# A change to a kernel

A Trainium2 kernel in raw Bass for eight cores. Each change is traced through the code before it is run; then its result is given, and at the end why.

## The inputs

From the reference program:

~~~python
D_MODEL = 1024
BATCH = 4
SEQ = 4096
DEPTH = 4
DEC_BATCH = 8
DEC_SEQ = 32
PAST_LEN = 1024
CHUNK = 64
N_MIXERS = 2
N_SGU_LAYERS = (DEPTH + 1) // 2
N_CONV_LAYERS = DEPTH // 2
SGU_CHUNK = 128
SGU_HEADS = 4
D_SGU_FFN = 6 * D_MODEL
D_SGU = D_SGU_FFN // 2
SGU_HEAD_DIM = D_SGU // SGU_HEADS
CONV_WIDTH = 31
CONV_STATE = CONV_WIDTH - 1
D_FF = -(-8 * D_MODEL // (3 * 256)) * 256
RMS_EPS = 1e-6
LN_EPS = 1e-5
kernel_name = "streaming_gmlp_conformer_conv_hybrid"
def setup_inputs(seed: int = 0) -> dict:
    key = jax.random.key(seed)
    ks = jax.random.split(key, 32)
    f32 = jnp.float32
    def nrm(k, shape, scale):
        return jax.random.normal(k, shape, f32) * scale
    def gain(k, shape):
        return 1.0 + 0.02 * jax.random.normal(k, shape, f32)
    return {
        "x_prompt": nrm(ks[0], (BATCH, SEQ, D_MODEL), 1.0),
        "x_sample": nrm(ks[1], (DEC_BATCH, DEC_SEQ, D_MODEL), 1.0),
        "state_conv": nrm(ks[2], (N_CONV_LAYERS, DEC_BATCH, CONV_STATE, D_MODEL), 0.5),
        "norm_mix_g": gain(ks[3], (DEPTH, D_MODEL)),
        "norm_ffn_g": gain(ks[4], (DEPTH, D_MODEL)),
        "norm_final_g": gain(ks[5], (D_MODEL,)),
        "sgu_w_in": nrm(ks[6], (N_SGU_LAYERS, D_MODEL, D_SGU_FFN), D_MODEL ** -0.5),
        "sgu_b_in": nrm(ks[7], (N_SGU_LAYERS, D_SGU_FFN), 0.02),
        "sgu_ln_g": gain(ks[8], (N_SGU_LAYERS, D_SGU)),
        "sgu_ln_b": nrm(ks[9], (N_SGU_LAYERS, D_SGU), 0.02),
        "sgu_w_s": nrm(ks[10], (N_SGU_LAYERS, SGU_HEADS, SGU_CHUNK, SGU_CHUNK), 0.5 * SGU_CHUNK ** -0.5),
        "sgu_b_s": gain(ks[11], (N_SGU_LAYERS, SGU_HEADS, SGU_CHUNK)),
        "sgu_w_out": nrm(ks[12], (N_SGU_LAYERS, D_SGU, D_MODEL), D_SGU ** -0.5),
        "sgu_b_out": nrm(ks[13], (N_SGU_LAYERS, D_MODEL), 0.02),
        "conv_w_pw1": nrm(ks[14], (N_CONV_LAYERS, D_MODEL, 2 * D_MODEL), D_MODEL ** -0.5),
        "conv_b_pw1": nrm(ks[15], (N_CONV_LAYERS, 2 * D_MODEL), 0.02),
        "conv_w_dw": nrm(ks[16], (N_CONV_LAYERS, CONV_WIDTH, D_MODEL), CONV_WIDTH ** -0.5),
        "conv_b_dw": nrm(ks[17], (N_CONV_LAYERS, D_MODEL), 0.02),
        "conv_ln_g": gain(ks[18], (N_CONV_LAYERS, D_MODEL)),
        "conv_ln_b": nrm(ks[19], (N_CONV_LAYERS, D_MODEL), 0.02),
        "conv_w_pw2": nrm(ks[20], (N_CONV_LAYERS, D_MODEL, D_MODEL), D_MODEL ** -0.5),
        "conv_b_pw2": nrm(ks[21], (N_CONV_LAYERS, D_MODEL), 0.02),
        "ffn_w_gate": nrm(ks[22], (DEPTH, D_MODEL, D_FF), D_MODEL ** -0.5),
        "ffn_w_up": nrm(ks[23], (DEPTH, D_MODEL, D_FF), D_MODEL ** -0.5),
        "ffn_w_down": nrm(ks[24], (DEPTH, D_FF, D_MODEL), D_FF ** -0.5),
    }
~~~

## The kernel

This version passes the check below. Parts that the changes do not touch are left out, as marked.

~~~python
import numpy as np
from contextlib import ExitStack
import concourse.bass as bass
import concourse.mybir as mybir
from concourse.bass_utils import run_bass_kernel_spmd
F32 = mybir.dt.float32
BF16 = mybir.dt.bfloat16
AF = mybir.ActivationFunctionType
ALU = mybir.AluOpType
NCORES = 8
D = 1024
KC = 8
# ... lines 13 to 35 left out
PP_COLS = _off
class Nothing:
    def then_inc(self, sem, n):
        return self
# ... lines 40 to 59 left out
    def wait_ge(self, sem, value):
        if self.raw is not None and self.seen.get(sem.name, 0) < value:
            self.seen[sem.name] = value
            self.raw.wait_ge(sem, value)
# ... lines 64 to 69 left out
    def tick(self, key):
        self.n += self.step
        self.value[key] = self.n
        return self.sem, self.step
    def at(self, key):
        return self.sem, self.value.get(key, 0)
    def last(self):
        return self.sem, self.n
def build_program():
    nc = bass.Bass("TRN2", target_bir_lowering=False)
    def din(name, shape):
        return nc.dram_tensor(name, list(shape), F32, kind="ExternalInput").ap()
    def dout(name, shape):
        return nc.dram_tensor(name, list(shape), F32, kind="ExternalOutput").ap()
# ... lines 84 to 86 left out
    pp_d = din("pp", [128, PP_COLS])
    mask_d = din("mask", [128, 128])
    same_d = din("same", [128, 128])
# ... lines 90 to 105 left out
    with ExitStack() as es:
        def sb(name, shape, dt):
            return es.enter_context(nc.sbuf_tensor(name, list(shape), dt))
        xA = sb("xA", [128, KC, 1152], F32)
        hA = sb("hA", [128, KC, 1152], BF16)
        BIG = sb("BIG", [128, 30720], BF16)
        AUX = sb("AUX", [128, 15872], BF16)
        RING = sb("RING", [128, NSLOT, SLOT], BF16)
        SQ = sb("SQ", [128, 2, KC, 384], BF16)
        FT = sb("FT", [128, 6, 384], F32)
        WSF = sb("WSF", [128, 4, 128], F32)
# ... lines 117 to 119 left out
        SAME = sb("SAME", [128, 128], BF16)
        WT = sb("WT", [128, 32 * 36], BF16)
        ONES = sb("ONES", [128, 128], BF16)
        PPS = sb("PPS", [128, PP_COLS], F32)
# ... lines 124 to 127 left out
        SC = sb("SC", [128, 4, 10], F32)
        EPS = sb("EPS", [128, 2], F32)
        FLAG = sb("FLAG", [128, 1], F32)
        ps = es.enter_context(nc.psum_tensor("ps", [128, 8, 512], F32))
        VS = SQ[:].rearrange("p a k n -> p (a k n)")[:, 0:2 * DSGU].bitcast(F32)
        VN = BIG[:, 0:10 * DSGU].rearrange("p (c n) -> p c n", n=DSGU)
        A_ = BIG[:, 0:22 * 1152].rearrange("p (c n) -> p c n", n=1152)
        GST = [BIG[:, 30720 - KC * 4 * n:30720].rearrange("p (c r n) -> p c r n", c=KC, r=4) for n in NT]
        GSTA = [BIG[:, 30720 - KC * 4 * n:30720].rearrange("p (c n) -> p c n", n=n) for n in NT]
        XT = [BIG[:, 0:KC * 4 * n].rearrange("p (c g n) -> p c g n", c=KC, g=4) for n in NT]
        CB16 = [BIG[:, 0:KC * 4 * NT[i]].rearrange("p (c n) -> p c n", c=KC)[:, :, 0:4 * NO[i]] for i in range(2)]
# ... lines 139 to 147 stand in the diff
        VT = AUX[:, 0:3 * 1024].bitcast(F32).rearrange("p (c n) -> p c n", n=512)
        GB = FT[:, 0:3, :].rearrange("p a n -> p (a n)")[:, 0:1024].rearrange("p (c n) -> p c n", n=512)
        RSB = WSF[:].rearrange("p h i -> p (h i)")
        CO = AUX[:, 0:4480].bitcast(F32).rearrange("p (b g n) -> p b g n", b=2, g=4)
        TW = AUX[:, 4480:4480 + NTW * 1152].rearrange("p (b d m) -> p b d m", b=NTW, d=9)
        CST = AUX[:, 14880:14880 + 2 * KC * 62].bitcast(F32).rearrange("p (c n) -> p c n", n=62)
        WTG = WT[:].rearrange("p (g d x q) -> p g d x q", g=32, d=9, x=1)
        SAMEB = SAME[:].rearrange("p (x c q) -> p x c q", x=1, q=4)
        def squares_of(kc):
            return SQL[:, kc] if kc < 5 else SQE[:, kc - 5]
        def pcol(name, idx):
            o = PP_LAYOUT[name] + idx
            return PPS[:, o:o + 1]
        def count(name, step=1):
            return Count(nc, es, name, step)
        c_mm = count("mm_done")
        c_sq = count("squares")
        c_ln = count("log_ms")
        c_rstd = count("rstd")
# ... lines 167 to 173 left out
        c_lna = count("ln_scalars_act")
        c_hc = count("conv_h")
        c_cst = count("constants")
# ... lines 177 to 194 left out
        c_lnd = count("ln_scalars_dve")
        c_lns = count("ln_sub")
        c_lnm = count("ln_mul")
        d_const = [count("d_const%d" % i, 16) for i in range(5)]
        d_x = {(tt, a): count("d_x%d_%d" % (tt, a), 16) for tt in range(3) for a in range(2)}
        d_y = {(tt, a): count("d_y%d_%d" % (tt, a), 16) for tt in range(3) for a in range(2)}
# ... lines 201 to 219 left out
        def bank(key):
            return group_no[key] % 8
# ... lines 222 to 263 left out
        def v_order(l, chunks):
            out = []
            first = 2 if l == 0 else 0
# ... lines 267 to 272 left out
        def next_site(site):
            kind, layer = site
# ... lines 275 to 277 left out
        def conv_cols(st, tt):
            first = ([0, 64, 160], [0, 96, 192])[st]
            return first[tt], (first + [NO[st]])[tt + 1] - first[tt]
# ... lines 281 to 286 left out
        LN_MEAN, LN_RSTD = (0, 1, 4), (2, 3, 5)
        def wait_x(e, st, site, m, tt):
            kind, layer = site
# ... lines 290 to 293 left out
            else:
                e.wait_ge(*d_x[tt, m // 4].at(st))
        def wait_bank(e, key):
            g = len(group_no)
            group_no[key] = g
            if g - 8 in freed_by:
                e.wait_ge(*freed_by[g - 8])
            return g % 8
        def free_bank(key, where):
            freed_by[group_no[key]] = where
# ... lines 304 to 310 left out
        def pe_stats(e, st, site, tiles, tt):
            c0, n = tiles[tt]
            key = ("norm", st, site, tt)
            b = wait_bank(e, key)
            for kc in range(KC):
                e.wait_ge(*c_sq.at((st, site, tt, kc)))
                mm = e.matmul(ps[:, b, 0:n], lhsT=ONES[:, :], rhs=SQ[:, tt % 2, kc, 0:n],
                              start=(kc == 0), stop=(kc == KC - 1))
            mm.then_inc(*c_mm.tick(key))
# ... lines 320 to 372 left out
        def pe_mix(e, st, l, dc, tiles, chunks):
            hd = dc // 6
            for tt, (c0, n) in enumerate(tiles):
                key = ("mix", st, l, dc, tt)
                b = wait_bank(e, key)
                for off, ci, rows, i0, w in mix_parts(st, c0, n):
                    e.wait_ge(*c_vn.at((st, l, ci)))
# ... lines 380 to 395 left out
        def pe_conv(e, st, layer, tiles_c1, tiles):
            l = layer // 2
            site = ("m", layer)
            for m2 in range(4):
                for tt, (c0, n) in enumerate(tiles_c1):
                    for j in range(2):
                        m = m2 * 2 + j
                        if m == 1 and tt == 0:
                            pe_stats(e, st, site, tiles_c1, 2)
                        for half in range(2):
# ... lines 406 to 409 left out
                            for kc in range(KC):
                                e.wait_ge(*c_h.at((st, site, tt, kc)))
                                mm = e.matmul(ps[:, b, 0:n], lhsT=w[:, kc, j * 128:(j + 1) * 128],
                                              rhs=hA[:, kc, c0:c0 + n], start=(kc == 0), stop=(kc == KC - 1))
                            mm.then_inc(*c_mm.tick(key))
            for gi in range(32):
# ... lines 416 to 420 left out
                for d in range(9):
                    mm = e.matmul(ps[:, b, 0:NO[st]], lhsT=TW[:, gi % NTW, d, :],
                                  rhs=XT[st][:, kc, g, d:d + NO[st]], start=(d == 0), stop=(d == 8))
                mm.then_inc(*c_mm.tick(key))
            ln_banks = {(tt, q): wait_bank(e, ("ln", st, l, tt, q)) for tt in range(3) for q in range(2)}
            for kc in range(KC):
                for tt in range(3):
# ... lines 428 to 441 stand in the diff
            w = ring_view(s, 0, 8, 512)
            off = (m % 4) * 128
            e.wait_ge(*c_hc.at((st, l, kc, tt)))
            mm = e.matmul(ps[:, b, 0:n], lhsT=w[:, kc, off:off + 128], rhs=hA[:, kc, c0:c0 + n],
                          start=(kc == 0), stop=(kc == KC - 1))
            if kc == KC - 1:
                mm.then_inc(*c_mm.tick(key))
        def pe_ln(e, st, l, tt, q, kc, b):
            t0, k = conv_cols(st, tt)
# ... lines 451 to 453 left out
            else:
                e.wait_ge(*c_sq.at((st, ("ln", l), kc)))
                src = squares_of(kc)[:, 0:4 * NO[st]]
            mm = e.matmul(ps[:, b, 0:4 * k].rearrange("p (q n) -> p q n", q=4), lhsT=ONES[:, :],
                          rhs=src.rearrange("p (q n) -> p q n", q=4)[:, :, t0:t0 + k],
                          start=(kc == 0), stop=(kc == KC - 1))
            if kc == KC - 1:
                mm.then_inc(*c_mm.tick(("ln", st, l, tt, q)))
        def pe_ffn(e, st, layer, tiles):
            site = ("f", layer)
            for mb in range(11):
                for tt, (c0, n) in enumerate(tiles):
                    for j in range(2):
                        if mb == 0 and tt == 0 and j == 1:
                            pe_stats(e, st, site, tiles, 2)
                        for half in range(2):
# ... lines 470 to 473 left out
                            for kc in range(KC):
                                e.wait_ge(*c_h.at((st, site, tt, kc)))
                                mm = e.matmul(ps[:, b, 0:n], lhsT=w[:, kc, j * 128:(j + 1) * 128],
                                              rhs=hA[:, kc, c0:c0 + n], start=(kc == 0), stop=(kc == KC - 1))
                            mm.then_inc(*c_mm.tick(key))
            for m, tt in DOWN_ORDER:
                if m == KC - 1 and tt > 0:
                    pe_stats(e, st, next_site(("f", layer)), tiles, tt - 1)
# ... lines 482 to 486 left out
                for kc in range(22):
                    e.wait_ge(*c_glu.at(("a", st, layer, kc, tt)))
                    mm = e.matmul(ps[:, b, 0:n], lhsT=w[:, kc, :], rhs=A_[:, kc, c0:c0 + n],
                                  start=(kc == 0), stop=(kc == 21))
                mm.then_inc(*c_mm.tick(key))
        def prog_pe(e):
            e.wait_ge(*c_cst.at("ones"))
            for st in range(NST):
                plan, t_final = tiles_of(st)
                for layer in range(DEPTH):
# ... lines 497 to 499 left out
                    else:
# ... lines 501 to 506 stand in the diff
                e.wait_ge(*c_mm.at(("norm", st, site, 0)))
            if (st, site, tt) == (1, ("m", 0), 0):
                e.wait_ge(*c_mm.at(("norm", 0, ("z", DEPTH), 2)))
            wait_x(e, st, site, kc, tt)
            e.activation(out=SQ[:, tt % 2, kc, 0:n], in_=xA[:, kc, c0:c0 + n],
                         func=AF.Square).then_inc(*c_sq.tick((st, site, tt, kc)))
        def act_rstd(e, st, site, tiles, tt):
            c0, n = tiles[tt]
            key = ("norm", st, site, tt)
            e.wait_ge(*c_mm.at(key))
            if tt == 2:
                e.wait_ge(*c_rstd.at((st, site, 0)))
                e.wait_ge(*c_h.at((st, site, 0, KC - 1)))
            if (st, site, tt) == (1, ("m", 0), 0):
                e.wait_ge(*c_h.at((0, ("z", DEPTH), 2, KC - 1)))
            e.activation(out=FT[:, tt % 2, 0:n], in_=ps[:, bank(key), 0:n], func=AF.Ln, scale=1.0 / D,
                         bias=EPS[:, 0:1]).then_inc(*c_ln.tick((st, site, tt)))
            free_bank(key, c_ln.at((st, site, tt)))
            e.wait_ge(*c_ln.at((st, site, tt)))
            e.activation(out=FT[:, 2 + tt % 2, 0:n], in_=FT[:, tt % 2, 0:n], func=AF.Exp,
                         scale=-0.5).then_inc(*c_rstd.tick((st, site, tt)))
        def act_norm_by_tile(e, st, site, tiles, first=0, end=3):
            for tt in range(first, end):
                for kc in range(KC):
                    if tt > 0 and kc == 3:
                        act_rstd(e, st, site, tiles, tt - 1)
                    act_square(e, st, site, tiles, tt, kc)
            if end == 3:
                act_rstd(e, st, site, tiles, 2)
# ... lines 536 to 544 stand in the diff
                key = ("v", st, l, nb, ci)
                if ci < 9:
                    dst = VN[0:rows, ci, nb * 512:(nb + 1) * 512]
                else:
                    dst = VS[0:32, nb * 512:(nb + 1) * 512]
                if l == 0 and nb < 2 and (tt, i) in ((0, 0), (1, 0)):
# ... lines 551 to 556 stand in the diff
                             func=AF.Gelu_apprx_tanh).then_inc(*c_vg.tick(key))
                if l == 0 and nb < 2 and tt < 2 and i == 3:
                    act_rstd(e, st, site, t_v, tt + 1)
                if nb == 2 and i == 0:
# ... lines 561 to 563 left out
                    e.activation(out=RSB, in_=ps[:, bank(rs), :], func=AF.Copy).then_inc(*c_rs.tick(rs))
                    free_bank(rs, c_rs.at(rs))
            for g, g0, g1, rows in v_groups(st, chunks):
                e.wait_ge(*c_vsc.at((st, l, g1 - 1, "mv")))
                e.activation(out=SC[0:rows, 0, g0:g1], in_=MV[0:rows, g0:g1, 1], func=AF.Ln,
                             bias=EPS[0:rows, 1:2]).then_inc(*c_vln.tick((st, l, g)))
# ... lines 570 to 575 stand in the diff
                    e.wait_ge(*c_mm.at(key))
                    if dc < NUG:
# ... lines 578 to 580 left out
                    e.activation(out=UG[:, dc % NUG, c0:c0 + n], in_=ps[:, bank(key), 0:n], func=AF.Gelu_apprx_tanh,
                                 bias=pcol("binu", l * 24 + dc)).then_inc(*c_ug.tick(key))
                    free_bank(key, c_ug.at(key))
# ... lines 584 to 586 left out
        def act_conv(e, st, layer, tiles_c1, tiles):
            l = layer // 2
            e.wait_ge(*c_mm.at(("dn", st, layer - 1, KC - 1, 2)))
            if st == 1:
                e.wait_ge(*c_tail.at((0, l, KC - 1)))
                e.wait_ge(*d_const[4].at("pastf"))
                e.activation(out=GSTA[st][:, :, 0:8], in_=TAIL[:, l, :, :],
                             func=AF.Copy).then_inc(*c_past.tick(("prompt", st, l)))
                e.activation(out=GSTA[st][:, :, 272:280], in_=PASTF[:, l, :, :],
                             func=AF.Copy).then_inc(*c_past.tick(("sample", st, l)))
            for m2 in range(4):
                for tt, (c0, n) in enumerate(tiles_c1):
                    for j in range(2):
# ... lines 600 to 603 left out
                        e.activation(out=FT[:, 4 + c_gate.n % 2, 0:n], in_=ps[:, bank(key), 0:n], func=AF.Sigmoid,
                                     bias=pcol("bpw1", l * 16 + 8 + m)).then_inc(*c_gate.tick(key))
                        free_bank(key, c_gate.at(key))
            for gi in range(32):
# ... lines 608 to 611 left out
                e.activation(out=CO[:, gi // 4 % 2, gi % 4, 0:NO[st]], in_=ps[:, bank(key), 0:NO[st]], func=AF.Identity,
                             bias=pcol("bdwq", l * 32 + gi)).then_inc(*c_cc.tick((st, l, gi)))
                free_bank(key, c_cc.at((st, l, gi)))
                if gi % 4 == 3 and gi >= 11:
                    act_conv_square(e, st, l, gi // 4 - 2)
            act_conv_square(e, st, l, KC - 2)
# ... lines 618 to 656 stand in the diff
            e.wait_ge(*c_lnd.at((st, l, tt, "var")))
            e.activation(out=rstd, in_=rstd, func=AF.Ln, bias=EPS[:, 1:2]).then_inc(
                *c_lna.tick((st, l, tt, "log")))
            e.wait_ge(*c_lna.at((st, l, tt, "log")))
            e.activation(out=rstd, in_=rstd, func=AF.Exp, scale=-0.5).then_inc(
                *c_lna.tick((st, l, tt, "rstd")))
        def act_silu(e, st, l, tiles, tt, kcs):
            c0, n = tiles[tt]
            for kc in kcs:
                e.wait_ge(*c_lnm.at((st, l, tt, kc)))
                for col, w, t0 in out_parts(st, tt, c0, n):
                    h = e.activation(out=hA[:, kc, col:col + w].rearrange("p (t q) -> p q t", q=4),
                                     in_=CC[st][:, kc, :].rearrange("p (q n) -> p q n", q=4)[:, :, t0:t0 + w // 4],
                                     func=AF.Silu, scale=pcol("clng", l * 8 + kc), bias=pcol("clnb", l * 8 + kc))
                h.then_inc(*c_hc.tick((st, l, kc, tt)))
        def act_ffn(e, st, layer, tiles):
            for mb in range(11):
                for tt, (c0, n) in enumerate(tiles):
                    for j in range(2):
# ... lines 676 to 678 left out
                        e.activation(out=FT[:, 4 + c_gate.n % 2, 0:n], in_=ps[:, bank(key), 0:n],
                                     func=AF.Silu).then_inc(*c_gate.tick(key))
                        free_bank(key, c_gate.at(key))
            site = next_site(("f", layer))
            for tt in range(2):
                for kc in range(KC - 2):
                    act_square(e, st, site, tiles, tt, kc)
            act_square(e, st, site, tiles, 0, 6)
            act_square(e, st, site, tiles, 0, 7)
            act_square(e, st, site, tiles, 1, 6)
            act_rstd(e, st, site, tiles, 0)
            for kc in range(KC - 2):
                act_square(e, st, site, tiles, 2, kc)
            act_square(e, st, site, tiles, 1, 7)
            act_rstd(e, st, site, tiles, 1)
            act_square(e, st, site, tiles, 2, 6)
            act_square(e, st, site, tiles, 2, 7)
# ... lines 696 to 701 stand in the diff
                for kc in range(KC):
                    act_square(e, st, site, tiles, 0, kc)
                act_rstd(e, st, site, tiles, 0)
# ... lines 705 to 712 left out
        def dve_h(e, st, site, tiles, tt, kcs):
            kind, layer = site
            c0, n = tiles[tt]
            e.wait_ge(*c_rstd.at((st, site, tt)))
            if kind == "z" and st == 1:
                e.wait_ge(*d_cst[0].at(1))
                e.wait_ge(*d_cst[1].at(1))
# ... lines 720 to 726 stand in the diff
            e.wait_ge(*d_ws.at((st, l)))
            e.wait_ge(*d_const[1].at("mask"))
            if (st, l) != (0, 0):
                e.wait_ge(*c_mm.at(("mix", st if l else 0, 1 - l, 23, 2)))
            for hd in range(4):
                e.tensor_tensor(out=WSM[:, hd, :], in0=WSF[:, hd, :], in1=MASK[:],
                                op=ALU.mult).then_inc(*c_wsm.tick((st, l, hd)))
        def dve_sgu(e, st, layer, t_v, tiles):
# ... lines 735 to 743 stand in the diff
                    dve_sgu_first(e, st, 0)
                if i == 0 and nb in (3, 4):
# ... lines 746 to 751 left out
                e.tensor_tensor(out=VT[0:rows, g % 3, :], in0=ps[0:rows, bank(key), :],
                                in1=BV[0:rows, nb * 512:(nb + 1) * 512], op=ALU.add).then_inc(*c_vb.tick(key))
                free_bank(key, c_vb.at(key))
# ... lines 755 to 760 left out
            for g, g0, g1, rows in v_groups(st, chunks):
                e.wait_ge(*c_vrs.at((st, l, g)))
                e.scalar_tensor_tensor(out=SC[0:rows, 3, g0:g1], in0=MV[0:rows, g0:g1, 0], scalar=-1.0,
                                       in1=SC[0:rows, 2, g0:g1], op0=ALU.mult, op1=ALU.mult).then_inc(
                                           *c_vsc.tick((st, l, g, "shift")))
            for (ci, cc0, rows, tt) in chunks:
                e.wait_ge(*c_vsc.at((st, l, 0 if rows == 128 else 1, "shift")))
                e.tensor_scalar(out=VN[0:rows, ci, :], in0=VN[0:rows, ci, :] if ci < 9 else VS[0:32, :],
                                scalar1=SC[0:rows, 2, ci:ci + 1], scalar2=SC[0:rows, 3, ci:ci + 1],
                                op0=ALU.mult, op1=ALU.add).then_inc(*c_vn.tick((st, l, ci)))
            if st == 1:
                e.tensor_scalar(out=VS[0:32, :], in0=VS[0:32, :], scalar1=SC[0:32, 2, 9:10],
                                scalar2=SC[0:32, 3, 9:10], op0=ALU.mult, op1=ALU.add).then_inc(
                                    *c_vs.tick((st, l, "norm")))
            for hd in range(4):
                for mc in range(6):
                    dc = hd * 6 + mc
                    for tt, (c0, n) in enumerate(tiles):
# ... lines 779 to 800 left out
                        e.tensor_tensor(out=UG[:, dc % NUG, c0:c0 + n], in0=FT[:, 4 + par, 0:n],
                                        in1=UG[:, dc % NUG, c0:c0 + n],
                                        op=ALU.mult).then_inc(*c_gated.tick((st, l, dc, tt)))
# ... lines 804 to 812 left out
        def dve_v_stats(e, st, l, group):
            nb, i, ci, cc0, rows, tt = group
            e.wait_ge(*c_vg.at(("v", st, l, nb, ci)))
            cols = slice(nb * 512, (nb + 1) * 512)
            e.bn_stats(out=STATS[0:rows, ci, nb, :], in_=VN[0:rows, ci, cols] if ci < 9 else VS[0:32, cols]).then_inc(
# ... lines 818 to 820 left out
            e.wait_ge(*c_vst.at((st, l, 5, ci)))
            e.bn_aggr(out=MV[0:rows, ci, :],
                      in_=STATS[0:rows, ci, :, :].rearrange("p a b -> p (a b)")).then_inc(
                          *c_vsc.tick((st, l, ci, "mv")))
        def dve_cb(e, st, l, hd):
# ... lines 826 to 828 left out
            for dc in range(6 * hd, 6 * hd + 6):
                e.scalar_tensor_tensor(out=CB[:, dc, :], in0=RSB[:, hd * 128:(hd + 1) * 128],
                                       scalar=pcol("lnb", l * 24 + dc), in1=BSB[:, hd, :],
                                       op0=ALU.mult, op1=ALU.add).then_inc(*c_cb.tick((st, l, dc)))
# ... lines 833 to 847 left out
        def dve_sample(e, st, l, nb):
# ... lines 849 to 851 left out
            e.tensor_tensor(out=VS[0:32, cols], in0=VS[0:32, cols], in1=GB[0:32, 0, :],
                            op=ALU.mult).then_inc(*c_vs.tick((st, l, nb, 0)))
# ... lines 854 to 857 left out
        def dve_conv(e, st, layer, tiles_c1, tiles):
# ... lines 859 to 863 left out
            for m2 in range(4):
                for tt, (c0, n) in enumerate(tiles_c1):
                    for j in range(2):
# ... lines 867 to 873 left out
                        t0 = (c0 - 96) // 4 if st == 0 else 8 + c0 // 4
# ... lines 875 to 878 left out
                        if n > nm:
# ... lines 880 to 893 left out
                            last = e.scalar_tensor_tensor(
                                out=CST[:, m, 30:62], in0=ps[:, b, nm:nm + 32], scalar=pcol("bpw1", l * 16 + m),
                                in1=FT[:, f, nm:nm + 32], op0=ALU.add, op1=ALU.mult)
# ... lines 897 to 900 left out
                        free_bank(key, c_glu.at(("pd", st, l, m, tt)))
                        if (st, l, tt) == (0, 0, 0):
                            e.wait_ge(*c_glu.at(("pd", st, l, m, tt)))
                            e.wait_ge(*d_const[3].at("flag"))
                            e.tensor_scalar(out=GST[st][:, m, :, 0:8], in0=GST[st][:, m, :, 0:8],
                                            scalar1=FLAG[:, 0:1], scalar2=None, op0=ALU.mult).then_inc(
# ... lines 907 to 913 left out
            for gi in range(32):
                if gi + NTW < 32:
                    dve_conv_weights(e, st, l, gi + NTW)
                if gi % 4 == 3 and gi >= 11:
# ... lines 918 to 948 stand in the diff
                            in0=WTG[:, gi].to_broadcast([128, 9, 32, 4]), in1=SAMEB.to_broadcast([128, 9, 32, 4]),
                            op=ALU.mult).then_inc(*c_tw.tick((st, l, gi)))
# ... lines 951 to 954 left out
        def dve_pw2(e, st, layer, tiles, m, tt):
            l = layer // 2
            c0, n = tiles[tt]
            key = ("pw2", st, l, m, tt)
            e.wait_ge(*c_mm.at(key))
            e.wait_ge(*c_x.at(("ffn", st, layer - 1, m, tt)))
            e.scalar_tensor_tensor(
                out=xA[:, m, c0:c0 + n], in0=ps[:, bank(key), 0:n], scalar=pcol("bpw2", l * 8 + m),
                in1=xA[:, m, c0:c0 + n], op0=ALU.add, op1=ALU.add).then_inc(
                    *c_x.tick(("mix", st, layer, m, tt)))
            free_bank(key, c_x.at(("mix", st, layer, m, tt)))
        def dve_ln_var(e, st, l, tt):
            t0, k = conv_cols(st, tt)
            n = 4 * k
            key = ("ln", st, l, tt, 1)
            var = FT[:, LN_RSTD[tt], 0:n]
            e.wait_ge(*c_mm.at(key))
# ... lines 972 to 978 stand in the diff
            for kc in kcs:
# ... lines 980 to 986 stand in the diff
            rstd = FT[:, LN_RSTD[tt], 0:4 * k].rearrange("p (q n) -> p q n", q=4)
            for kc in kcs:
                c = CC[st][:, kc, :].rearrange("p (q n) -> p q n", q=4)[:, :, t0:t0 + k]
                e.wait_ge(*c_lns.at((st, l, tt, kc)))
                e.wait_ge(*c_lna.at((st, l, tt, "rstd")))
                e.tensor_tensor(out=c, in0=c, in1=rstd, op=ALU.mult).then_inc(*c_lnm.tick((st, l, tt, kc)))
        def dve_ffn(e, st, layer, tiles):
            for mb in range(11):
                for tt, (c0, n) in enumerate(tiles):
                    for j in range(2):
# ... lines 997 to 1004 left out
                        e.tensor_tensor(out=A_[:, mc, c0:c0 + n], in0=ps[:, bank(key), 0:n],
                                        in1=FT[:, 4 + c_glu.n % 2, 0:n], op=ALU.mult).then_inc(
                                            *c_glu.tick(c_glu.n + 1))
                        c_glu.value[("a", st, layer, mc, tt)] = c_glu.n
                        free_bank(key, c_glu.at(("a", st, layer, mc, tt)))
# ... lines 1010 to 1012 left out
            for m, tt in DOWN_ORDER:
# ... lines 1014 to 1019 left out
                e.tensor_tensor(out=xA[:, m, c0:c0 + n], in0=ps[:, bank(key), 0:n], in1=xA[:, m, c0:c0 + n],
                                op=ALU.add).then_inc(*c_x.tick(("ffn", st, layer, m, tt)))
                free_bank(key, c_x.at(("ffn", st, layer, m, tt)))
# ... lines 1023 to 1026 left out
            dve_h(e, st, site, tiles, 2, range(KC))
        def prog_dve(e):
# ... lines 1029 to 1036 stand in the diff
                dve_h(e, st, ("m", 0), plan[0][0], 0, range(KC))
                for layer in range(DEPTH):
# ... lines 1039 to 1057 left out
        def prog_pool(e):
            for st in range(NST):
                for layer in range(DEPTH):
# ... lines 1061 to 1066 stand in the diff
                                ring_load(e, ("wu", st, l, idx // 2), [w_in[l, :, idx * 128:idx * 128 + 256]])
                            elif what == "wo":
                                for s in range(2):
# ... lines 1070 to 1076 stand in the diff
                            ring_load(e, ("wp1", st, l, m2), [w_pw1[l, :, m2 * 256:(m2 + 1) * 256],
                                                              w_pw1[l, :, D + m2 * 256:D + (m2 + 1) * 256]])
                        for s in range(2):
                            ring_load(e, ("wp2", st, l, s), [w_pw2[l, :, s * 512:(s + 1) * 512]])
                    for mb in range(11):
                        if layer % 2 == 1 and mb == 0:
                            e.wait_ge(*c_sq.at((st, ("ln", l), KC - 1)))
                        ring_load(e, ("wgu", st, layer, mb), [w_gate[layer, :, mb * 256:(mb + 1) * 256],
                                                              w_up[layer, :, mb * 256:(mb + 1) * 256]])
# ... lines 1086 to 1097 stand in the diff
                        in_=bs_d[l].partition_broadcast(128)).then_inc(*d_bs.tick((st, l)))
            if not first:
                e.wait_ge(*c_mm.at(("conv", ps_, pl_, 31)))
                e.wait_ge(*c_gated.at((ps_, pl_, 23, 2)))
# ... lines 1102 to 1113 stand in the diff
                        e.wait_ge(*c_h.at((st, ("m", layer), 2, KC - 1)))
                    else:
                        e.wait_ge(*c_vs.at((st, l, nb - 1, 1)))
                    for q, row in enumerate((lngr_d, lnbr_d)):
                        e.dma_start(out=GB[0:32, q, :],
                                    in_=row[l, nb * 512:(nb + 1) * 512].partition_broadcast(32)).then_inc(
                                        *d_gb[q].tick((l, nb)))
                e.wait_ge(*c_vs.at((st, l, 5, 1)))
                e.dma_start(out=vout[l], in_=VS[0:32, :]).then_inc(*d_v.tick(l))
        def sp_bias(e, st, l, nb):
            e.dma_start(out=BV[:, nb * 512:(nb + 1) * 512],
                        in_=binv_d[l, nb * 512:(nb + 1) * 512].partition_broadcast(128)).then_inc(
                            *d_bv[nb].tick((st, l)))
        def sp_x(e, st, tt):
            g0, T = ST_COLS[st]
            c0, n = [(0, 384), (384, 384), (768, T - 768)][tt]
            for a in range(2):
                if st == 1:
                    e.wait_ge(*c_h.at((0, ("z", DEPTH), tt, 4 * a + 3)))
                    e.wait_ge(*c_sq.at((0, ("z", DEPTH), tt, 4 * a + 3)))
                e.dma_start(out=xA[:, 4 * a:4 * a + 4, c0:c0 + n],
                            in_=xT[:, 4 * a:4 * a + 4, g0 + c0:g0 + c0 + n]).then_inc(*d_x[tt, a].tick(st))
        def sp_conv(e, st, l):
            for kc in range(KC):
                sp_conv_in(e, st, l, kc)
            for kc in range(KC):
# ... lines 1140 to 1145 stand in the diff
            for tt in range(3):
                e.wait_ge(*c_glu.at(("pd", st, l, kc, tt)))
# ... lines 1148 to 1158 left out
        def sp_conv_out(e, st, l, kc):
# ... lines 1160 to 1165 left out
            for g in range(4):
                e.wait_ge(*c_cc.at((st, l, 4 * kc + g)))
# ... lines 1168 to 1195 stand in the diff
        for prog in programs:
            prog(Engine(None, ""))
# ... lines 1198 to 1224 left out
def kernel(x_prompt, x_sample, state_conv, norm_mix_g, norm_ffn_g, norm_final_g,
# ... lines 1226 to 1230 left out
    pp = np.zeros((128, PP_COLS), np.float32)
# ... lines 1232 to 1250 left out
    same = np.repeat(np.repeat(np.eye(32, dtype=np.float32), 4, axis=1), 4, axis=0)
# ... lines 1252 to 1312 left out
~~~

## The check

Each version is built for the chip and then run in the instruction-level simulator with its race detector on. The run must end, and the outputs must be finite and agree with the reference within bounds. A version can fail by a data race, a semaphore race, a deadlock, NaN or inf, wrong values, a read of memory that it has not written, or a refusal by the build. The simulator fills memory that was never written with NaN and refuses most reads of bytes that still belong to an earlier tile. The race detector takes semaphore waits and drains, with what follows from them, as order. Queue order serves between TensorE's matmuls and transposes, except in the row-tile case below; on another engine it does not order a compute instruction's write after an earlier compute instruction's read, whatever the distance. It also counts as data races, when nothing orders them, two engines on one PSUM bank and 32-partition quadrant, reads included; two matmuls from different row tiles of one tiling mode into one bank and quadrant; and two Pool instructions in which different Q7 cores both read or both write the same 16 partitions, the cores being counted from each operand's start partition. A wait on an engine's compute instruction covers its earlier compute instructions. Most reads of SBUF or PSUM bytes last written under another tensor's name are refused, padding included.

## Change 1, to the kernel above

~~~diff
--- before.py
+++ after.py
@@ -139,9 +139,9 @@
         CC = [BIG[:, 9216:9216 + 2 * KC * 4 * n].bitcast(F32).rearrange("p (c n) -> p c n", c=KC) for n in NO]
         SQE = BIG[:, 27136:27136 + 3 * 1120].rearrange("p (c n) -> p c n", n=1120)
         SQL = SQ[:].rearrange("p a k n -> p (a k n)")[:, 0:5 * 1120].rearrange("p (c n) -> p c n", n=1120)
-        YS = [AUX[:, 0:6144].bitcast(F32).rearrange("p (c n) -> p c n", n=384),
-              AUX[:, 6144:12288].bitcast(F32).rearrange("p (c n) -> p c n", n=384),
-              BIG[:, 0:6144].bitcast(F32).rearrange("p (c n) -> p c n", n=384)]
+        YS = [[t.bitcast(F32).rearrange("p (c n) -> p c n", c=KC) for t in at] for at in (
+            (BIG[:, 25344:29440], AUX[:, 3072:9216], BIG[:, 18432:24576]),
+            (AUX[:, 0:6144], AUX[:, 6144:12288], BIG[:, 0:6144]))]
         UG = AUX[:, 0:NUG * 1152].rearrange("p (c n) -> p c n", n=1152)
         BV = AUX[:, 9216:9216 + 2 * DSGU].bitcast(F32)
         CB = BV.rearrange("p (c n) -> p c n", n=128)
@@ -428,14 +428,18 @@
                     for q in range(2):
                         pe_ln(e, st, l, tt, q, kc, ln_banks[tt, q])
             for tt, (c0, n) in enumerate(tiles):
-                banks = [wait_bank(e, ("pw2", st, l, m, tt)) for m in range(KC)] if tt == 0 else []
-                for kc in range(KC):
-                    for m in range(KC):
-                        if len(banks) == m:
-                            banks.append(wait_bank(e, ("pw2", st, l, m, tt)))
-                        pe_pw2(e, st, l, m, tt, kc, banks[m], c0, n)
-            for tt in range(2):
-                pe_stats(e, st, ("f", layer), tiles, tt)
+                if tt == 0:
+                    banks = [wait_bank(e, ("pw2", st, l, m, 0)) for m in range(KC)]
+                    for kc in range(KC):
+                        for m in range(KC):
+                            pe_pw2(e, st, l, m, tt, kc, banks[m], c0, n)
+                    continue
+                for m in range(KC):
+                    if m == 6:
+                        pe_stats(e, st, ("f", layer), tiles, tt - 1)
+                    b = wait_bank(e, ("pw2", st, l, m, tt))
+                    for kc in range(KC):
+                        pe_pw2(e, st, l, m, tt, kc, b, c0, n)
         def pe_pw2(e, st, l, m, tt, kc, b, c0, n):
             key = ("pw2", st, l, m, tt)
             s = wait_weights(e, ("wp2", st, l, m // 4), key)
@@ -501,6 +505,9 @@
                         pe_conv(e, st, layer, t_a, t_b)
                     pe_ffn(e, st, layer, t_f)
                 pe_stats(e, st, ("z", DEPTH), t_final, 2)
+        def wait_y(e, tt, st):
+            for a in range(2):
+                e.wait_ge(*d_y[tt, a].at(st))
         def act_square(e, st, site, tiles, tt, kc):
             c0, n = tiles[tt]
             if tt == 2:
@@ -536,9 +543,6 @@
         def act_sgu(e, st, layer, t_v, tiles):
             l = layer // 2
             chunks = chunks_of(t_v, st)
-            if (st, l) == (1, 0):
-                for c in d_y.values():
-                    e.wait_ge(*c.at(0))
             site = ("m", layer)
             e.wait_ge(*d_const[0].at("pp"))
             for g, (nb, i, ci, cc0, rows, tt) in enumerate(v_order(l, chunks)):
@@ -551,6 +555,9 @@
                     for kc in range(KC):
                         act_square(e, st, site, t_v, tt + 1, kc)
                 e.wait_ge(*c_vb.at(key))
+                if (st, l, ci) == (1, 0, 6):
+                    for t in (0, 2):
+                        wait_y(e, t, 0)
                 if ci == 9:
                     e.wait_ge(*c_mm.at(("norm", st, site, 2)))
                 e.activation(out=dst, in_=VT[0:rows, g % 3, :],
@@ -570,6 +577,8 @@
                 e.wait_ge(*c_vln.at((st, l, g)))
                 e.activation(out=SC[0:rows, 2, g0:g1], in_=SC[0:rows, 0, g0:g1], func=AF.Exp,
                              scale=-0.5).then_inc(*c_vrs.tick((st, l, g)))
+            if (st, l) == (1, 0):
+                wait_y(e, 1, 0)
             for dc in range(24):
                 for tt, (c0, n) in enumerate(tiles):
                     key = ("u", st, l, dc, tt)
@@ -618,39 +627,33 @@
             e.activation(out=SC[:, 1, 0:1], in_=EPS[:, 1:2], func=AF.Ln)
             act_conv_square(e, st, l, KC - 1)
             for tt in range(3):
-                act_ln_mean(e, st, l, tt)
+                act_ln_mean2(e, st, l, tt)
             for tt in range(3):
                 act_ln_rstd(e, st, l, tt)
+            e.activation(out=SC[:, 1, 0:1], in_=EPS[:, 1:2], func=AF.Silu)
             act_silu(e, st, l, tiles, 0, range(KC))
             act_silu(e, st, l, tiles, 1, range(KC))
+            act_silu(e, st, l, tiles, 2, range(3))
             for kc in range(KC):
                 act_square(e, st, ("f", layer), tiles, 0, kc)
-            act_silu(e, st, l, tiles, 2, range(3))
-            for kc in range(KC):
-                act_square(e, st, ("f", layer), tiles, 1, kc)
             act_silu(e, st, l, tiles, 2, range(3, KC))
             act_rstd(e, st, ("f", layer), tiles, 0)
-            act_rstd(e, st, ("f", layer), tiles, 1)
-            for kc in range(KC):
-                act_square(e, st, ("f", layer), tiles, 2, kc)
-            act_rstd(e, st, ("f", layer), tiles, 2)
+            for tt in (1, 2):
+                for kc in range(KC):
+                    act_square(e, st, ("f", layer), tiles, tt, kc)
+                act_rstd(e, st, ("f", layer), tiles, tt)
         def wait_conv_out(e, st, l, kc):
             e.wait_ge(*d_co[kc % 2].at((st, l, kc)))
         def act_conv_square(e, st, l, kc):
             wait_conv_out(e, st, l, kc)
             e.activation(out=squares_of(kc)[:, 0:4 * NO[st]], in_=CC[st][:, kc, :],
                          func=AF.Square).then_inc(*c_sq.tick((st, ("ln", l), kc)))
-        def act_ln_mean(e, st, l, tt):
+        def act_ln_mean2(e, st, l, tt):
             t0, k = conv_cols(st, tt)
-            n = 4 * k
             key = ("ln", st, l, tt, 0)
-            mean, rstd = FT[:, LN_MEAN[tt], 0:n], FT[:, LN_RSTD[tt], 0:n]
             e.wait_ge(*c_mm.at(key))
-            e.activation(out=mean, in_=ps[:, bank(key), 0:n], func=AF.Copy,
-                         scale=1.0 / D).then_inc(*c_lna.tick((st, l, tt, "mean")))
-            e.activation(out=rstd, in_=ps[:, bank(key), 0:n], func=AF.Square,
+            e.activation(out=FT[:, LN_RSTD[tt], 0:4 * k], in_=ps[:, bank(key), 0:4 * k], func=AF.Square,
                          scale=1.0 / D).then_inc(*c_lna.tick((st, l, tt, "mean2")))
-            free_bank(key, c_lna.at((st, l, tt, "mean2")))
         def act_ln_rstd(e, st, l, tt):
             t0, k = conv_cols(st, tt)
             rstd = FT[:, LN_RSTD[tt], 0:4 * k]
@@ -696,6 +699,7 @@
             act_rstd(e, st, site, tiles, 2)
         def prog_act(e):
             e.wait_ge(*c_cst.at("ones"))
+            e.activation(out=SC[:, 1, 0:1], in_=EPS[:, 1:2], func=AF.Ln)
             for st in range(NST):
                 plan, t_final = tiles_of(st)
                 site, tiles = ("m", 0), plan[0][0]
@@ -720,7 +724,7 @@
             for kc in kcs:
                 wait_x(e, st, site, kc, tt)
                 e.scalar_tensor_tensor(
-                    out=YS[tt][:, kc, 0:n] if kind == "z" else hA[:, kc, c0:c0 + n], in0=xA[:, kc, c0:c0 + n],
+                    out=YS[st][tt][:, kc, 0:n] if kind == "z" else hA[:, kc, c0:c0 + n], in0=xA[:, kc, c0:c0 + n],
                     scalar=pcol(GAIN[kind], (layer % DEPTH) * KC + kc), in1=FT[:, 2 + tt % 2, 0:n],
                     op0=ALU.mult, op1=ALU.mult).then_inc(*c_h.tick((st, site, tt, kc)))
         def dve_sgu_first(e, st, l):
@@ -735,9 +739,6 @@
             l = layer // 2
             chunks = chunks_of(t_v, st)
             groups = v_order(l, chunks)
-            if (st, l) == (1, 0):
-                for c in d_y.values():
-                    e.wait_ge(*c.at(0))
             for g, (nb, i, ci, cc0, rows, tt) in enumerate(groups):
                 key = ("v", st, l, nb, ci)
                 if l == 0 and (nb, i) == (2, 0):
@@ -918,31 +919,43 @@
                     dve_conv_copy(e, st, l, gi // 4 - 2)
             dve_conv_copy(e, st, l, KC - 2)
             dve_conv_copy(e, st, l, KC - 1)
+            dve_ln_mean(e, st, l, 0)
             dve_ln_var(e, st, l, 0)
-            dve_ln_sub(e, st, l, 0, (0, 1))
+            dve_ln_sub(e, st, l, 0, (0,))
+            dve_ln_mean(e, st, l, 1)
             dve_ln_var(e, st, l, 1)
-            dve_ln_sub(e, st, l, 0, (2, 3))
+            dve_ln_sub(e, st, l, 0, (1,))
+            dve_ln_mean(e, st, l, 2)
             dve_ln_var(e, st, l, 2)
-            dve_ln_sub(e, st, l, 0, range(4, KC))
-            dve_ln_mul(e, st, l, 0, range(KC))
-            for tt, pause in ((1, 5), (2, 2)):
-                dve_ln_sub(e, st, l, tt, (0,))
-                for m in range(KC):
-                    if m + 1 < KC:
-                        dve_ln_sub(e, st, l, tt, (m + 1,))
-                    dve_ln_mul(e, st, l, tt, (m,))
-                    if m == pause:
-                        for k in range(KC):
-                            dve_pw2(e, st, layer, tiles, k, tt - 1)
-            for m in range(4):
-                dve_pw2(e, st, layer, tiles, m, 2)
+            dve_ln_run(e, st, l, 0, 0, KC, 2)
+            dve_ln_sub(e, st, l, 1, (0,))
+            dve_ln_run(e, st, l, 1, 0, KC, 1)
+            dve_ln_sub(e, st, l, 2, (0,))
+            dve_ln_run(e, st, l, 2, 0, 3, 1)
+            for m in range(KC):
+                dve_pw2(e, st, layer, tiles, m, 0)
+            dve_ln_run(e, st, l, 2, 3, KC, 1)
+            for m in range(KC):
+                dve_pw2(e, st, layer, tiles, m, 1)
             dve_h(e, st, ("f", layer), tiles, 0, range(KC))
-            for m in range(4, KC):
+            for m in range(KC):
                 dve_pw2(e, st, layer, tiles, m, 2)
             for tt in (1, 2):
                 dve_h(e, st, ("f", layer), tiles, tt, range(KC))
+        def dve_ln_run(e, st, l, tt, first, end, lead):
+            for m in range(first, end):
+                if m + lead < KC:
+                    dve_ln_sub(e, st, l, tt, (m + lead,))
+                dve_ln_mul(e, st, l, tt, (m,))
+        def dve_ln_mean(e, st, l, tt):
+            t0, k = conv_cols(st, tt)
+            key = ("ln", st, l, tt, 0)
+            e.wait_ge(*c_lna.at((st, l, tt, "mean2")))
+            e.tensor_scalar(out=FT[:, LN_MEAN[tt], 0:4 * k], in0=ps[:, bank(key), 0:4 * k], scalar1=1.0 / D,
+                            scalar2=None, op0=ALU.mult).then_inc(*c_lnd.tick((st, l, tt, "mean")))
         def dve_conv_weights(e, st, l, gi):
             e.wait_ge(*d_wt.at((st, l)))
+            e.wait_ge(*d_const[2].at("same"))
             if gi >= NTW:
                 e.wait_ge(*c_mm.at(("conv", st, l, gi - NTW)))
             e.tensor_tensor(out=TW[:, gi % NTW].rearrange("p d (c q) -> p d c q", q=4),
@@ -972,7 +985,8 @@
             e.wait_ge(*c_lna.at((st, l, tt, "mean2")))
             e.scalar_tensor_tensor(out=var, in0=ps[:, bank(key), 0:n], scalar=1.0 / D, in1=var,
                                    op0=ALU.mult, op1=ALU.subtract).then_inc(*c_lnd.tick((st, l, tt, "var")))
-            free_bank(key, c_lnd.at((st, l, tt, "var")))
+            for q in range(2):
+                free_bank(("ln", st, l, tt, q), c_lnd.at((st, l, tt, "var")))
         def dve_ln_sub(e, st, l, tt, kcs):
             t0, k = conv_cols(st, tt)
             mean = FT[:, LN_MEAN[tt], 0:4 * k].rearrange("p (q n) -> p q n", q=4)
@@ -980,7 +994,7 @@
                 c = CC[st][:, kc, :].rearrange("p (q n) -> p q n", q=4)[:, :, t0:t0 + k]
                 e.wait_ge(*c_sq.at((st, ("ln", l), kc)))
                 e.wait_ge(*c_cs.at((st, l, kc)))
-                e.wait_ge(*c_lna.at((st, l, tt, "mean")))
+                e.wait_ge(*c_lnd.at((st, l, tt, "mean")))
                 e.tensor_tensor(out=c, in0=c, in1=mean, op=ALU.subtract).then_inc(*c_lns.tick((st, l, tt, kc)))
         def dve_ln_mul(e, st, l, tt, kcs):
             t0, k = conv_cols(st, tt)
@@ -1029,8 +1043,6 @@
             e.memset(ONES[:], 1.0)
             e.memset(EPS[:, 0:1], RMS_EPS)
             e.memset(EPS[:, 1:2], LN_EPS).then_inc(*c_cst.tick("ones"))
-            e.wait_ge(*d_const[2].at("same"))
-            e.tensor_copy(out=SAME[:], in_=WSF[:, 0, :]).then_inc(*c_cst.tick("same"))
             e.wait_ge(*d_const[0].at("pp"))
             for st in range(NST):
                 plan, t_final = tiles_of(st)
@@ -1061,6 +1073,9 @@
                     l = layer // 2
                     if layer % 2 == 0:
                         for nb in range(6):
+                            if (st, l) == (0, 0) and nb in (1, 2):
+                                for a in range(2):
+                                    e.wait_ge(*d_x[nb, a].at(0))
                             ring_load(e, ("wv", st, l, nb), [w_in[l, :, DSGU + nb * 512:DSGU + (nb + 1) * 512]])
                         for what, idx in SGU_ORDER:
                             if what == "u" and idx % 2 == 0:
@@ -1070,7 +1085,9 @@
                                     ring_load(e, ("wo", st, l, idx, s),
                                               [w_out[l, idx * 768:(idx + 1) * 768, s * 512:(s + 1) * 512]])
                     else:
-                        if st + l > 0:
+                        if st + l == 0:
+                            e.dma_start(out=SAME[:], in_=same_d).then_inc(*d_const[2].tick("same"))
+                        else:
                             e.wait_ge(*c_tw.at((st if l else 0, 1 - l, 31)))
                         e.dma_start(out=WT[:], in_=wt_d[l]).then_inc(*d_wt.tick((st, l)))
                         for m2 in range(4):
@@ -1086,12 +1103,9 @@
                     for m in range(KC):
                         ring_load(e, ("wd", st, layer, m), [w_down[layer, :, m * 128:(m + 1) * 128]])
         def sp_sgu(e, st, l):
-            layer = 2 * l
             first = (st, l) == (0, 0)
             ps_, pl_ = (st, 0) if l else (0, 1)
-            if first:
-                e.wait_ge(*c_cst.at("same"))
-            else:
+            if not first:
                 e.wait_ge(*c_cb.at((ps_, pl_, 23)))
             e.dma_start(out=WSF[:], in_=wsT_d[l]).then_inc(*d_ws.tick((st, l)))
             e.dma_start(out=BSB[:].rearrange("p h i -> p (h i)"),
@@ -1102,12 +1116,11 @@
                 if ps_ == 1:
                     e.wait_ge(*d_cst[0].at(pl_))
                     e.wait_ge(*d_cst[1].at(pl_))
-                if (st, l) == (1, 0):
-                    for c in d_y.values():
-                        e.wait_ge(*c.at(0))
             for nb in range(6):
-                if not (first and nb == 0):
+                if not (first and nb < 2):
                     sp_bias(e, st, l, nb)
+        def sp_sample(e, st, l):
+            layer = 2 * l
             if st == 1:
                 for nb in range(6):
                     if nb == 0:
@@ -1140,6 +1153,7 @@
                 sp_conv_out(e, st, l, kc)
             if st == 1:
                 e.wait_ge(*c_glu.at(("pd", st, l, KC - 1, 2)))
+                e.wait_ge(*c_sq.at((st, ("ln", l), KC - 1)))
                 e.dma_start(out=convT[:, l, 0, :, :], in_=CST[:, :, 0:30]).then_inc(*d_cst[0].tick(l))
                 e.dma_start(out=convT[:, l, 1, :, :], in_=CST[:, :, 32:62]).then_inc(*d_cst[1].tick(l))
         def sp_conv_in(e, st, l, kc):
@@ -1168,28 +1182,33 @@
                 e.dma_start(out=CC[st][32 * g:32 * g + 32, kc, :].rearrange("p (q n) -> p q n", q=4),
                             in_=CO[:, kc % 2, g, 0:NO[st]]).then_inc(*d_co[kc % 2].tick((st, l, kc)))
         def prog_sp(e):
-            for tt in range(3):
-                sp_x(e, 0, tt)
-                if tt == 0:
-                    e.dma_start(out=PPS[:], in_=pp_d).then_inc(*d_const[0].tick("pp"))
-                    e.dma_start(out=WSF[:, 0, 0:128], in_=same_d).then_inc(*d_const[2].tick("same"))
-                    sp_bias(e, 0, 0, 0)
+            sp_x(e, 0, 0)
+            e.dma_start(out=PPS[:], in_=pp_d).then_inc(*d_const[0].tick("pp"))
+            sp_bias(e, 0, 0, 0)
+            sp_x(e, 0, 1)
+            sp_bias(e, 0, 0, 1)
+            sp_x(e, 0, 2)
             e.dma_start(out=MASK[:], in_=mask_d).then_inc(*d_const[1].tick("mask"))
+            sp_sgu(e, 0, 0)
             e.dma_start(out=FLAG[:], in_=flag_d).then_inc(*d_const[3].tick("flag"))
             e.dma_start(out=PASTF[:], in_=pastT).then_inc(*d_const[4].tick("pastf"))
             for st in range(NST):
                 for l in range(2):
-                    sp_sgu(e, st, l)
+                    if l == 1:
+                        sp_sgu(e, st, l)
+                    sp_sample(e, st, l)
                     sp_conv(e, st, l)
+                if st == 0:
+                    sp_sgu(e, 1, 0)
+                    for tt in range(3):
+                        sp_x(e, 1, tt)
                 _, t_final = tiles_of(st)
                 for tt, (c0, n) in enumerate(t_final):
                     o = c0 - 128 if st == 0 else MAIN1 + c0
                     for a in range(2):
                         e.wait_ge(*c_h.at((st, ("z", DEPTH), tt, 4 * a + 3)))
                         e.dma_start(out=yT[:, 4 * a:4 * a + 4, o:o + n],
-                                    in_=YS[tt][:, 4 * a:4 * a + 4, 0:n]).then_inc(*d_y[tt, a].tick(st))
-                    if st == 0:
-                        sp_x(e, 1, tt)
+                                    in_=YS[st][tt][:, 4 * a:4 * a + 4, 0:n]).then_inc(*d_y[tt, a].tick(st))
             for c in list(d_y.values()) + d_cst + [d_v]:
                 e.wait_ge(*c.last())
         programs = (prog_pe, prog_act, prog_dve, prog_pool, prog_sp)
~~~

### Trace

1. The diff, hunk by hunk.
- `YS` becomes per stage. Stage 0 uses BIG[25344:29440], AUX[3072:9216], BIG[18432:24576]; stage 1 keeps the old views.
- PE: pw2 tiles 1 and 2 run m-outer, with `pe_stats` of tile tt-1 at m == 6.
- ACT: `wait_y`; the y waits move to ci == 6 and before the u loop.
- ACT: LN mean is removed, one Silu and one Ln dummy write to `SC[:, 1, 0:1]` are added, and silu/square/rstd are reordered.
- DVE: y waits go, `dve_ln_mean` reads PSUM, sub/mul/pw2 are reordered, both LN banks are freed at "var", and SAME is no longer copied.
- Pool: d_x waits before wv 1 and 2; SAME arrives by a Pool DMA.
- SP: `sp_sgu` splits from `sp_sample`, `sp_sgu(1,0)` and all stage 1 x loads precede the stage 0 y stores, and convT gets a c_sq wait.

2. Sizes of `YS[0]`. Tile 0 has 4096 bf16 = 2048 fp32 = 8 x 256. `o = c0 - 128` puts the first final column at 128, and `conv_cols` gives 64*4 = 256 columns there. The other two have 6144/2/8 = 384, enough for any tile. `A_` ends at 22*1152 = 25344, exactly where tile 0 starts, so a tile 0 store beside down matmuls touches no A_ byte.

3. Can z tile 2 overwrite A_ chunks still being read? BIG[18432:24576] lies inside A_. `dve_h` waits c_rstd of (z, 2), whose stats matmul PE issues after `pe_ffn`; c_mm of it covers every down matmul. AUX[3072:9216] held CO and TW: the CO DMAs are waited by `wait_conv_out`, and the conv matmuls precede the FFN. Closed.

4. Who overwrites stage 0 y sources before their DMA has read them? VN chunk ci is BIG[3072ci:3072ci+3072]. YS[0][2] is chunks 6 and 7; YS[0][0] touches 8 and 9. ACT waits d_y tiles 0 and 2 at ci == 6; chunks 0 to 5 end at 18432. Part of `v_order` is left out; the chunk list is used in ascending order where shown. Chunk 9 of VN is written only by DVE normalisation, after c_vrs, hence after ACT's wait. VT is AUX[0:3072], below YS[0][1]. UG's first writer is ACT after `wait_y(e, 1, 0)`, and DVE's product follows it. BV is AUX[9216:15360], starting where YS[0][1] ends.

5. Is the early `sp_sgu(e, 1, 0)` safe? It waits `c_cb.at((0,1,23))` before WSF and BSB, then conv (0,1,31) and c_gated (0,1,23,2) before BV. That covers RSB, TW and CB readers. CST overlaps BV above 14880, but the printed CST write belongs to the sample columns of stage 1. The later FFN uses FT and BIG. Closed.

6. Does the SP order deadlock? `sp_x(1, tt)` waits c_h and c_sq of z (0, tt). DVE's z work waits only rstd, and no y DMA. The y stores follow, and ACT's stage 1 waits come after. The convT wait on c_sq (ln, 7) needs d_co of kc 7, whose DMA SP issued earlier. No cycle. The d_y wait of 16 precedes the stage 1 increments through the whole stage, so no other increment can meet it.

7. Bias and SAME. `sp_bias` 0 and 1 are issued once each, and `sp_sgu` skips nb < 2 only when first. SAME is bf16 and `same_d` is F32, so the DMA casts; the Trainium skill page on DMA allows a cast only from GpSimd, and this one is on Pool. Its reader waits `d_const[2].at("same")`. WSF's dropped wait guarded the removed copy. Pool's d_x waits depend on three dependency-free SP loads.

8. The LN bank. ACT reads bank q = 0 for Square; DVE waits "mean2" and then reads the same bank. The PSUM page of the Trainium skill counts two readers on a bank as a collision, and this wait separates them. The operand is fp32 PSUM into SBUF, one PSUM input, legal for VectorE. "var" comes later on DVE and also waited mean2, so `free_bank` for both q covers both readers. Copy times 1/D and multiply by 1/D give the same mean.

9. FT slots. Mean goes to FT 0, 1, 4. Could DVE's write to FT 4 race DVE's own gate read? mean2 follows PE LN, which follows conv, whose input DMAs wait c_glu; that chain orders it. Readers of FT 0 and 1 (subtract) precede pw2 of that tile, and `act_rstd` of the f site waits stats over squares of those x values. FT 4 and 5 are next written by FFN gates, which need c_h (f, 0), issued on DVE after `dve_ln_run(2, 3, 8)`. `act_rstd` tile 2 waits c_h of tile 0. Closed.

10. Sub/mul by hand. Tile 0: subs 0 and 1 done; lead 2 gives m = 0 sub 2, m = 3 sub 5, m = 5 sub 7, m = 6 and 7 none. Tile 1: sub 0, lead 1 reaches 7. Tile 2: trips 0..2 sub 1, 2, 3; trips 3..7 sub 4..7. Each (tt, kc) is subtracted once before its multiply, with c_lns waited.

11. Cycle test across PE, ACT, DVE. pw2 tile 0 needs silu 0, whose muls are done. ACT silu 2 (0..2) needs muls issued before DVE pw2 0. ACT squares 0 then need DVE pw2 0. PE tile 1 takes groups g..g+5, norm 0 is g+6, m 6 and 7 are g+7 and g+8. Norm 0 needs squares 0, available. DVE pw2 1 finishes, then `dve_h` 0 needs rstd 0, which ACT reaches after silu 2 (3..7), whose muls precede pw2 1 on DVE. Tile 2: m0 = g+9 needs g+1; m5 = g+14 needs g+6, freed by ACT's Ln; norm 1 = g+15 needs g+7. Stats f 2 sits in `pe_ffn` after a j = 0 group needing only h 0. All progress.

12. hA overwrite. `dve_h` (f, 0) waits norm 0, issued after all tile 0 pw2 matmuls; (f, 1) waits norm 1, inside tile 2 and after tile 1. SQ slot 0 and the SQL bytes: squares need c_x of pw2, after the LN matmuls.

13. Dummy activations. The Ln and Silu writes to `SC[:, 1, 0:1]` are separated by ACT's own c_lna "log" wait, which covers the earlier instruction. EPS is ready by `c_cst.at("ones")`. Printed readers of SC use rows 0, 2 and 3.

14. Weighing: no fault found. The riskiest new access is ACT's stage 1 write into VN chunks 6 to 8 over stage 0 y data, closed by `wait_y(e, t, 0)` at ci == 6; the remaining doubt is the left-out `v_order` and ring code. The forecast is a pass.

Verdict before the run: it passes the check (chance of passing: 82 in 100).

### Result

The version passed the check. It also gave the right result on a Trainium2 chip.

## Why change 1 passed

A near version failed with a data race:

~~~text
PsumBankConflict: PSUM bank conflict (core 0): DVE READ(ps) and the earlier Activation READ(ps) both use PSUM bank 4, partitions 0-31, and nothing orders them: the earlier instruction is Activation instruction #352 and engine DVE is only synchronized with Activation instructions through #349.
Prior Instruction I-29266 : ACT Activation out=[dt.float32@FT_set+768:[[2304, 128], [1, 256]]] in=[dt.float32@ps_set+2048:[[4096, 128], [1, 256]], 0, 0.0009765625, 0] func=ActivationFunctionType.Square  update:S[ln_scalars_act]++1
[cut]
~~~

From that version to this one:

~~~diff
--- before.py
+++ after.py
@@ -951,5 +951,5 @@
             t0, k = conv_cols(st, tt)
             key = ("ln", st, l, tt, 0)
-            e.wait_ge(*c_mm.at(key))
+            e.wait_ge(*c_lna.at((st, l, tt, "mean2")))
             e.tensor_scalar(out=FT[:, LN_MEAN[tt], 0:4 * k], in0=ps[:, bank(key), 0:4 * k], scalar1=1.0 / D,
                             scalar2=None, op0=ALU.mult).then_inc(*c_lnd.tick((st, l, tt, "mean")))
~~~

The place most easily broken is the LN sum bank, which now has two readers on different engines. ACT squares it in `act_ln_mean2`. DVE scales the same bank in `dve_ln_mean`, work that ACT's removed Copy did before.

`c_mm.at(key)` shows only that PE has finished the sum; it does not order DVE against ACT. The near version waited on that alone. Its message names a DVE READ(ps) and Activation #352, a Square with scale 0.0009765625 (1/1024) updating `ln_scalars_act`, on bank 4, partitions 0-31, with DVE synchronized only through #349.

This version waits on `c_lna.at((st, l, tt, "mean2"))`, the increment attached to that Square, so DVE starts after ACT's read has completed. The rule that two engines may not be on one bank and quadrant unordered, reads included, is in the check's text and the message. The PSUM page states it for the chip too, with wrong data for colliding readers.

Reuse is also safe: both LN banks are freed at `c_lnd` "var". That instruction waits on "mean2" itself and follows the mean read on DVE, so the wait covers both DVE reads.

The moved y waits hold as well: `YS[0]` tiles 0 and 2 lie in VN chunks 6 to 9, and ACT waits for them at `ci == 6`. Tile 1 is awaited before the u loop.

The trace in hindsight. Step 8 decided it: it found the two readers of the bank and the "mean2" wait that separates them. Step 14 ranked the VN write over stage 0 y data as riskier; the near version failed at step 8's place.

Step 6 is false in "DVE's z work waits only rstd": `dve_h` also calls `wait_x`, and at stage 1 waits on both `d_cst`. None of these is a y DMA, so no cycle follows.

Step 7 is false in "three dependency-free SP loads": Pool waits on `d_x[nb, a]` for nb 1, 2 and a 0, 1, four DMAs.

Step 4 rested on the left-out part of `v_order`, and step 2 inferred the 256 columns of tile 0 of the final norm from `conv_cols`. The pass settles both, and the doubt about the ring code, for the check; the chip run gave the right result.

To carry over. When part of the work on a PSUM bank moves to another engine, check that the second reader waits on the first reader's completion and not only on the matmul, and that the bank is freed after both.
